# A change to a kernel

A Trainium2 kernel in raw Bass. Each change is traced through the code before it is run; then its result is given, and at the end why.

## The inputs

From the reference program:

~~~python
D_MODEL = 1024
BATCH = 1
SEQ = 256
DEPTH = 2
GRID_W = 64
CTX_LEN = 256
EPS = 1e-6
N_MOD = 9
DN_HEADS = 4
DN_HEAD_DIM = 128
DN_WIDTH = DN_HEADS * DN_HEAD_DIM
CONV_WIDTH = 3
DN_CHUNK = 64
DIFF_HEADS = 4
DIFF_QK_DIM = 64
DIFF_V_DIM = 2 * DIFF_QK_DIM
DIFF_WIDTH = DIFF_HEADS * DIFF_V_DIM
Q_BLOCK = 128
ROPE_BASE = 10000.0
RET_HEADS = 8
RET_KEY_DIM = D_MODEL // RET_HEADS
RET_VALUE_DIM = 2 * RET_KEY_DIM
RET_V_WIDTH = RET_HEADS * RET_VALUE_DIM
RET_CHUNK = 64
D_FF = 2816
N_AB_LAYERS = (DEPTH + 1) // 2
N_RET_LAYERS = DEPTH // 2
AB_SIZES = [DN_WIDTH] * 4 + [2 * DN_HEADS] * 2 + [DIFF_WIDTH] * 3
AB_IN = sum(AB_SIZES)
RET_SIZES = [RET_HEADS * RET_KEY_DIM] * 2 + [RET_V_WIDTH] * 2
RET_IN = sum(RET_SIZES)
kernel_name = "hybrid_deltanet_diffattn_retention_macaron_dit"
F32 = jnp.float32
~~~

The reference program's inputs, by name, type and shape:

~~~text
x: float32 [1, 256, 1024]
c: float32 [1, 1024]
ctx: float32 [1, 256, 1024]
c_ctx: float32 [1024]
ada_w: float32 [2, 1024, 9216]
ada_b: float32 [2, 9216]
norm_w: float32 [2, 3, 1024]
final_norm_w: float32 [1024]
ffn_w_in: float32 [2, 2, 1024, 5632]
ffn_w_out: float32 [2, 2, 2816, 1024]
ab_w_in: float32 [1, 1024, 3600]
ab_conv_w: float32 [1, 3, 1536]
dn_A_log: float32 [1, 2, 4]
dn_dt_bias: float32 [1, 2, 4]
dn_norm_w: float32 [1, 128]
diff_lambda: float32 [1, 4, 64]
diff_subln_w: float32 [1, 128]
ab_w_out: float32 [1, 1024, 1024]
ret_w_in: float32 [1, 1024, 6144]
ret_decay_logit: float32 [1, 2, 8]
ret_w_out: float32 [1, 2048, 1024]
~~~

## The kernel

This version passes the check below. Parts that the changes do not touch are left out, as marked.

~~~python
import math
import numpy as np
import concourse.bass as bass
from concourse import mybir
F32 = mybir.dt.float32
F32R = mybir.dt.float32r
BF16 = mybir.dt.bfloat16
ALU = mybir.AluOpType
ACT = mybir.ActivationFunctionType
AX = mybir.AxisListType
P = 128
D = 1024
KD = D // P
SEQ = 256
T = 2 * SEQ
NT = T // P
# ... lines 17 to 19 left out
DNH, DFH, RH = 4, 4, 8
# ... lines 21 to 23 left out
CTX, LAT = slice(0, SEQ), slice(SEQ, T)
NEG = -1.0e30
LEVELS = 7
C_ID, C_ONE, C_TRIF, C_TRIB, C_CUTF, C_CUTB, C_ROTD, C_ROTR = range(8)
C_COSD, C_SIND = 8 * P, 8 * P + SEQ
NCONST = 8 * P + 2 * SEQ
def constants():
# ... lines 31 to 46 left out
    inv = f32(10000.0) ** (-np.arange(0, axis, 2, dtype=f32) / f32(axis))
    tok = np.arange(SEQ)
    row, col = (tok // 64).astype(f32), (tok % 64).astype(f32)
    ang = np.zeros((P, SEQ), f32)
    for p in range(P):
# ... lines 52 to 63 stand in the diff
    ret = [np.asarray(t, f32).reshape(2, P, SEQ).transpose(1, 0, 2).reshape(P, 2 * SEQ) for t in tables]
    invr = f32(10000.0) ** (-np.linspace(0.0, 1.0, 64, dtype=f32))
    angr = np.concatenate([invr, invr])[:, None] * tok[None, :].astype(f32)
    ret = np.concatenate(ret + [np.cos(angr), np.sin(angr)], axis=1).astype(f32)
    return const.astype(f32), levels, ret
class Tally:
    def __init__(self, sem):
        self.sem, self.n, self.i, self.k = sem, 0, 0, 0
    def inc(self, instruction, by=1):
        instruction.then_inc(self.sem, by)
        self.n += by
# ... lines 75 to 77 left out
        self.i, self.k, self.at = i, k, self.n
    def wait_by(self, eng):
        eng.wait_ge(self.sem, self.now())
# ... lines 81 to 84 left out
def stages(names):
    return {name: n + 1 for n, name in enumerate(names)}
def build(nc, a):
    sems = {}
    def sem(name):
        if name not in sems:
            sems[name] = nc.alloc_semaphore(name)
        return sems[name]
# ... lines 93 to 95 left out
    def put(name, shape, dt=F32, at=None):
        size = int(np.prod(shape[1:])) * (2 if dt == BF16 else 4)
        if at is None:
            at = cursor[0]
            cursor[0] += (size + 31) // 32 * 32
            assert cursor[0] <= end, (name, cursor[0], end)
        return nc.alloc_sbuf_tensor_at(name, shape, dt, offset=at), at
    x, _ = put("x", [P, KD, T])
    h_hi, at_h = put("h_hi", [P, KD, T], F32R)
    h_lo, _ = put("h_lo", [P, KD, T], F32R)
# ... lines 106 to 112 left out
    silu_c, _ = put("silu_c", [P, 2, D])
    ada_product, _ = put("ada_product", [P, D], BF16)
    at_r = cursor[0]
    cursor[0] += 72 * 1024
    sil, at_sil = put("sil", [P, 2, T])
    prod, at_prod = put("prod", [P, 2, T])
    const, _ = put("const", [P, NCONST])
    mcol, _ = put("mcol", [P, 2, NADA])
    mbias, _ = put("mbias", [P, NADA])
    norm_g, _ = put("norm_g", [P, 7, KD])
    mod, _ = put("mod", [P, 6, 3, 2, KD])
    mod_tmp, _ = put("mod_tmp", [P, 2, KD])
    conv_w, _ = put("conv_w", [P, 12, 3])
    vecs, _ = put("vecs", [P, 8])
    gate_in, _ = put("gate_in", [P, 2, 32])
    small, _ = put("small", [P, 512])
    hid_hi, _ = put("hid_hi", [P, FA, T], F32R, at=at_r)
    hid_lo, _ = put("hid_lo", [P, FA, T], F32R, at=at_r + FA * T * 4)
    ada0, _ = put("ada0", [P, KD, D], at=at_r)
    c_cols = small[:, 440:440 + 2 * KD]
    KB = 1024
    dn, _ = put("dn", [P, 4, DNH, T], at=at_r)
    df, _ = put("df", [P, 3 * DFH, T], at=at_r + 32 * KB)
    df_v, _ = put("df_v", [P, NT, DFH, P], at=at_r + 56 * KB)
    df_o, _ = put("df_o", [P, NT, DFH, P], at=at_r + 64 * KB)
# ... lines 138 to 151 stand in the diff
    df_sq, _ = put("df_sq", [P, NT * DFH, P], at=at_r)
    y_df, _ = put("y_df", [P, DFH, T], at=at_h + 24 * KB)
    rq, _ = put("rq", [P, RH, SEQ], at=at_r)
    rk, _ = put("rk", [P, RH, T], at=at_r + 8 * KB)
    rv, _ = put("rv", [P, NT, 2 * D], at=at_r + 24 * KB)
    rg, _ = put("rg", [P, 16, SEQ], at=at_r + 56 * KB)
    ry_hi, _ = put("ry_hi", [P, 16, SEQ], F32R, at=at_r + 56 * KB)
    ry_lo, _ = put("ry_lo", [P, 16, SEQ], F32R, at=at_r + 8 * KB)
    rc, _ = put("rc", [P, 12 * SEQ], at=at_ada)
# ... lines 161 to 164 left out
    r_square, _ = put("r_square", [P, 2 * SEQ], at=at_h + 28 * KB)
    ps = nc.alloc_psum_tensor("ps", [P, 8, 512], F32)
    NRM = 4
    def c_(i):
        return const[:, i * P:(i + 1) * P]
    ident, ones = c_(C_ID), c_(C_ONE)
    def over(ap, n):
        return ap.unsqueeze(1).to_broadcast([P, n, ap.shape[1]])
    def spread(ap, n):
        return ap.unsqueeze(2).to_broadcast([P, ap.shape[1], n])
    runs = []
    def run(name, n, elems, source):
        s0 = sum(r[2] for r in runs)
# ... lines 178 to 203 left out
    R = {r[0]: r for r in runs}
    STEPS = sum(r[2] for r in runs)
    ELEMS = [r[3] for r in runs for _ in range(r[2])]
    def walk(eng, name, body, tallies=(), skip=0):
        _, s0, n, _, _ = R[name]
# ... lines 209 to 254 left out
        for part, nf in (("a", FA), ("b", FB)):
# ... lines 256 to 258 left out
    ADA_SHIFT = KD
    ADA_START = 2 * KD
    c_loaded, x_loaded = sem("c_loaded"), sem("x_loaded")
    ada0_ready, ada0_done = [sem(f"ada0_ready{k}") for k in range(KD)], sem("ada0_done")
    def sp_program(sp):
# ... lines 264 to 267 left out
        sp.dma_start(const[:], a["const"]).then_inc(x_loaded, 16)
# ... lines 269 to 277 left out
        for name, s0, n, elems, source in runs:
# ... lines 279 to 283 left out
            first = 0
            if s0 == 0:
                load(0, 0, 0, wait=False)
                load(1, 1, 1, wait=False)
                first = 2
# ... lines 289 to 302 left out
    def pool_program(pool):
        def tile(t, slot, wait=True):
            if wait:
                pool.wait_ge(ada_dot, 2 * t - 2)
            index = t if isinstance(t, int) and t < ADA_SHIFT else t - ADA_START + ADA_SHIFT
# ... lines 308 to 310 left out
            tile(t, t % 2, wait=t >= 2)
        for t in range(2):
            pool.wait_ge(ada_dot, 2 * (ADA_SHIFT - 1 + t))
            tile(ADA_START + t, t, wait=False)
# ... lines 315 to 321 stand in the diff
        pool_retention(pool)
    def split_hi(act, s, slot, elems):
        act.wait_ge(raw_ready[slot], 8 * (s - slot) + 16)
        if not (isinstance(s, int) and s < 2):
            act.wait_ge(step_done, s - 1)
        act.activation(w_hi[slot][:, 0:elems], w_raw[slot][:, 0:elems], ACT.Copy).then_inc(hi_ready, 1)
    def act_up(act, name, cols):
        n = cols.stop - cols.start
        def body(s, slot, r, ahead):
# ... lines 331 to 335 left out
            act.activation(hid_hi[:, bass.ds(r, 1), cols].rearrange("p a n -> p (a n)"), prod[:, slot, 0:n],
                           ACT.Copy).then_inc(hidden_hi, 1)
# ... lines 338 to 357 left out
    warm_root, _ = put("warm_root", [P, 1])
    warmed = sem("warmed")
    def act_down_norm(act, name, norm, cols):
        s0 = R[name][1]
# ... lines 362 to 369 left out
    def act_root(act, norm, t0, scale):
        k = norms.index(norm)
        act.wait_ge(ssq_done, sums_before(norm) + (KD if norm == "n00" else 1))
        act.activation(norm_columns(norm, t0, 0), ps[:, NRM, t0:NT], ACT.Sqrt, bias=vecs[:, 2:3],
                       scale=scale).then_inc(root_done, 1)
# ... lines 375 to 442 left out
    order_v = Tally(sem("vector_order"))
# ... lines 444 to 477 left out
        total = streams[-1][1].stop - streams[0][1].start
# ... lines 479 to 507 left out
        order_v.inc(dve.scalar_tensor_tensor(out=mod[:, k, 0], in0=mod_tmp[:], scalar=1.0,
                                             in1=over(norm_g[:, k, :], 2), op0=ALU.add, op1=ALU.mult))
# ... lines 510 to 520 left out
        first = 320 + 16 * norms.index(norm) + at
# ... lines 522 to 621 left out
    def products(pe, out, slot, off, nk, rhs_hi, rhs_lo, first=True, last=True):
# ... lines 623 to 653 left out
        s0 = R[name][1]
# ... lines 655 to 675 left out
    def pe_rstd(pe, norm, t0):
        pe.wait_ge(inverse_done, norms.index(norm) + 1)
        inverse = norm_columns(norm, 0, 8)
# ... lines 679 to 683 left out
        for part, nf in (("a", FA), ("b", FB)):
# ... lines 685 to 688 left out
    def tensor_program(pe):
# ... lines 690 to 694 left out
        for k in range(KD):
            pe.wait_ge(ada0_ready[k], 16)
            for n in range(KD):
                mm = pe.matmul(ps[:, 5, 2 * n:2 * n + 2], ada0[:, k, n * P:(n + 1) * P],
                               c_cols[:, 2 * k:2 * k + 2], start=k == 0 and n == 0, stop=k == KD - 1,
                               skip_group_check=True)
# ... lines 701 to 709 left out
        pe_down(pe, "about", KD, lambda k: h_hi[:, k, :], lambda k: h_lo[:, k, :], ALL, norm="n02",
                ready=about_ready)
# ... lines 712 to 717 left out
        pe_down(pe, "retout", 16, lambda k: ry_hi[:, k, :], lambda k: ry_lo[:, k, :], LAT, norm="n12", t0=2,
                ready=lambda k: pe.wait_ge(r_lo, k // 2 + 1))
# ... lines 720 to 724 left out
    S_Z_END = R["about"][1]
    ab_turned, ab_placed = sem("ab_turned"), sem("ab_placed")
    gates, _ = put("gates", [P, 12, 32])
    ab_tok, G_Y, G_ABS, G_EXP, G_S, G_S2, G_POLY, G_OUT = (gates[:, n, :] for n in range(8))
    log_decay, beta, g_tmp = gates[:, 8, :], gates[:, 9, :], gates[:, 10, :]
# ... lines 730 to 737 stand in the diff
    at_mixed = [put(f"at_mixed{i}", [P, T], at=at_r + (8 + 2 * i) * KB)[0] for i in range(2)]
    at_turned = [put(f"at_turned{i}", [P, T], at=at_r + (12 + 2 * i) * KB)[0] for i in range(2)]
    abs_ready, exp_ready = sem("abs_ready"), sem("exp_ready")
# ... lines 741 to 760 left out
        order_v.inc(dve.scalar_tensor_tensor(out=p, in0=p, scalar=1.0, in1=s, op0=ALU.add, op1=ALU.mult))
        order_v.inc(dve.tensor_scalar(ab, y, 0.0, None, ALU.max))
        order_v.wait_by(dve)
        order_v.inc(dve.scalar_tensor_tensor(out=out, in0=p, scalar=2.0, in1=ab, op0=ALU.mult, op1=ALU.add))
        order_v.wait_by(dve)
    def act_softplus(act, n, use):
        act.wait_ge(abs_ready, use)
        act.activation(G_EXP[:, 0:n], G_ABS[:, 0:n], ACT.Exp, scale=-1.0).then_inc(exp_ready, 1)
# ... lines 769 to 816 left out
        for kt in range(nk // P):
# ... lines 818 to 824 left out
        for kt in range(nk // P):
# ... lines 826 to 903 left out
    conv_center, conv_out = sem("conv_center"), sem("conv_out")
    gate_exp, gates_ready = sem("gate_exp"), sem("gates_ready")
# ... lines 906 to 908 left out
    k_tok_done, v_tok_done = sem("k_tok_done"), sem("v_tok_done")
    k_back, k_feat_done = sem("k_back"), sem("k_feat_done")
# ... lines 911 to 1001 left out
    df_turned, df_placed = sem("df_turned"), sem("df_placed")
# ... lines 1003 to 1027 left out
    def act_turn_df(act):
        for t in range(NT):
            act.wait_ge(df_turned, t + 1)
            act.activation(y_df[:, :, t * P:(t + 1) * P], ps[:, (7, 4)[t % 2], :].rearrange("p (h d) -> p h d", h=4),
                           ACT.Copy, scale=vecs[:, 1:2]).then_inc(df_placed, 1)
    def pe_qk_sums(pe):
        pe.wait_ge(qk_squared, 1)
        for w in range(2):
            for t in range(NT):
                for h in range(DNH):
                    col = 16 * w + 4 * t + h
# ... lines 1039 to 1041 left out
    def pe_turn_kv(pe):
        pe.wait_ge(acc_free, S_Z_END + 2)
        pe.wait_ge(qk_inverse, 1)
        for t in range(NT):
            tt = slice(t * P, (t + 1) * P)
            if t >= 2:
                pe.wait_ge(k_tok_done, t - 1)
                pe.wait_ge(v_tok_done, t - 1)
# ... lines 1050 to 1058 left out
    def pe_turn_back(pe, t):
        pe.wait_ge(k_tok_done, t + 1)
        if t >= 2:
            pe.wait_ge(k_feat_done, t - 1)
# ... lines 1063 to 1065 left out
    def act_turn_kv(act):
        act_turn_df(act)
        act.dma_start(levels[:], a["levels"]).then_inc(levels_ready, 16)
        for t in range(NT + 1):
            if t < NT:
                act.wait_ge(v_turned_dn, t + 1)
                act.activation(v_tok[:, t].rearrange("p h d -> p (h d)"), ps[:, 2 + t % 2, :], ACT.Copy) \
                   .then_inc(v_tok_done, 1)
            if t:
                act.wait_ge(k_back, t)
                act.activation(dn[:, 1, :, (t - 1) * P:t * P],
                               ps[:, 6 - t % 2, :].rearrange("p (h d) -> p h d", h=4), ACT.Copy).then_inc(k_feat_done, 1)
        act.wait_ge(acc_free, S_Z_END + 2)
        act_silu_z(act, 1)
    def dve_turn_kv(dve):
        for t in range(NT):
# ... lines 1082 to 1304 stand in the diff
    o_heads = dn_o[:].rearrange("p t h d -> p (t h) d")
    o_stat = [small[:, 112 + 16 * n:128 + 16 * n] for n in range(3)]
# ... lines 1307 to 1313 stand in the diff
        act.activation(warm_root[:], vecs[:, 2:3], ACT.Sqrt).then_inc(warmed, 1)
        deltanet_done(act)
        def split(c):
            act.activation(h_hi[:, c, :], y_chunk(c), ACT.Copy).then_inc(y_hi_done, 1)
# ... lines 1318 to 1322 left out
        act.activation(o_stat[1], o_stat[0], ACT.Sqrt, bias=vecs[:, 2:3], scale=1.0 / P).then_inc(o_rooted, 1)
# ... lines 1324 to 1328 left out
    def dve_merge(dve):
        deltanet_done(dve)
        def split(c):
            dve.wait_ge(y_hi_done, c + 1)
            dve.tensor_tensor(h_lo[:, c, :], y_chunk(c), h_hi[:, c, :].bitcast(F32), ALU.subtract).then_inc(y_lo_done, 1)
# ... lines 1334 to 1346 left out
        for half in range(2):
            hh = slice(8 * half, 8 * half + 8)
            dve.tensor_tensor(o_heads[:, hh], o_heads[:, hh], spread(o_stat[2][:, hh], P), ALU.mult).then_inc(o_scaled, 1)
# ... lines 1350 to 1418 left out
    lg, _ = put("lg", [P, 32])
    rs, _ = put("rs", [P, 2, 6])
# ... lines 1421 to 1423 left out
    r_turned, r_gated, r_hi, r_lo = (sem(f"ret_{n}") for n in ("turned", "gated", "hi", "lo"))
# ... lines 1425 to 1569 left out
        for name, out, total in (("retq", q_out, 0), ("retk", k_out, 4)):
# ... lines 1571 to 1668 left out
    const, levels, ret = constants()
# ... lines 1670 to 1705 left out
~~~

## The check

Each version is built for the chip and then run in the instruction-level simulator with its race detector on. The run must end, and the outputs must be finite and agree with the reference within bounds. A version can fail by a data race, a semaphore race, a deadlock, NaN or inf, wrong values, a read of memory that it has not written, or a refusal by the build. The simulator fills memory that was never written with NaN and refuses most reads of bytes that still belong to an earlier tile.

## Change 1, to the kernel above

~~~diff
--- before.py
+++ after.py
@@ -52,12 +52,12 @@
         q = p % 64
         ang[p] = (row if q < 32 else col) * inv[q % 16]
     const = np.concatenate([np.asarray(b, f32) for b in blocks] + [np.cos(ang), np.sin(ang)], axis=1)
-    levels = np.zeros((2, LEVELS, P, P), f32)
+    levels = np.zeros((LEVELS, P, P), f32)
     for s in range(LEVELS):
         b = 1 << s
         m = ((n // (2 * b)) == (j // (2 * b))) & ((n // b) % 2 == 1) & ((j // b) % 2 == 0)
-        levels[0, s], levels[1, s] = m, m.T
-    levels = np.ascontiguousarray(levels.transpose(2, 0, 1, 3).reshape(P, 2 * LEVELS * P))
+        levels[s] = m | m.T
+    levels = np.ascontiguousarray(levels.transpose(1, 0, 2).reshape(P, LEVELS * P))
     ii = np.arange(SEQ)[None, :].astype(f32)
     jj = np.arange(SEQ)[:, None].astype(f32)
     tables = [np.abs(ii - jj), (jj <= ii), (jj >= ii), SEQ + ii - jj, SEQ - ii + jj]
@@ -138,14 +138,29 @@
     k_tok, _ = put("k_tok", [P, NT, DNH, P], at=at_r + 32 * KB)
     v_tok, _ = put("v_tok", [P, NT, DNH, P], at=at_r + 40 * KB)
     dn_sq, _ = put("dn_sq", [P, 2, DNH, T], at=at_r + 48 * KB)
-    gram_t, delta_t, sys_t, cut_t, inv_n, inv_t, xbuf, v_new, state, k_stage = ([None, None] for _ in range(10))
-    spots = [at_r + 48 * KB + 2 * KB * i for i in range(8)] + [at_h + 2 * KB * i for i in range(12)]
+    decay, coup, cut, xb, nrm, trn, turned, k_decay, eg, q_eg = ([None, None] for _ in range(10))
+    state, v_new, resid = ([None, None] for _ in range(3))
+    spots = [at_r + (48 + 2 * i) * KB for i in range(8)] + [at_h + 2 * KB * i for i in range(12)]
+    for c in range(2):
+        s0 = spots[10 * c:10 * c + 10]
+        decay[c], _ = put(f"decay{c}", [P, 2, DNH, P], at=s0[0])
+        nrm[c], _ = put(f"inv{c}", [P, 2, DNH, P], at=s0[2])
+        k_decay[c], _ = put(f"k_decay{c}", [P, 2, DNH, P], at=s0[2])
+        trn[c], _ = put(f"inv_t{c}", [P, 2, DNH, P], at=s0[4])
+        coup[c], _ = put(f"coup{c}", [P, DNH, P], at=s0[6])
+        cut[c], _ = put(f"cut{c}", [P, DNH, P], at=s0[7])
+        xb[c], _ = put(f"xbuf{c}", [P, DNH, P], at=s0[8])
+        turned[c], _ = put(f"turned{c}", [P, DNH, P], at=s0[9])
+        eg[c], _ = put(f"grown{c}", [P, 2, DNH, P], at=at_ring + (0, 16)[c] * KB + 4 * KB)
+        q_eg[c], _ = put(f"q_grown{c}", [P, 2, DNH, P], at=(at_sil, at_prod)[c])
     for d in range(2):
-        for buf, name in ((delta_t, "decay_t"), (gram_t, "qk_t"), (sys_t, "sys_t"), (cut_t, "cut_t"),
-                          (inv_n, "inv"), (inv_t, "inv_t"), (xbuf, "xbuf"), (v_new, "v_new"),
-                          (state, "state"), (k_stage, "k_stage")):
-            buf[d], _ = put(f"{name}{d}", [P, DNH, P], at=spots.pop(0))
-    levels, _ = put("levels", [P, 2 * LEVELS * P], at=at_r + 64 * KB)
+        state[d], _ = put(f"state{d}", [P, DNH, P], at=at_ring - 16 * KB + (4 + 2 * d) * KB)
+        v_new[d], _ = put(f"v_new{d}", [P, DNH, P], at=at_ring - 8 * KB + (4 + 2 * d) * KB)
+        resid[d], _ = put(f"resid{d}", [P, DNH, P], at=at_ring + 8 * KB + (4 + 2 * d) * KB)
+    levels, _ = put("levels", [P, LEVELS * P], at=at_r + 64 * KB)
+    g_sums, _ = put("g_sums", [P, 3, 32], at=at_r + 68 * KB)
+    g_rest, _ = put("g_rest", [P, 2, 32], at=at_r + 68 * KB + 512)
+    g_exps, _ = put("g_exps", [P, 2, 32], at=at_r + 69 * KB)
     dn_o, _ = put("dn_o", [P, NT, DNH, P], at=at_r + 16 * KB)
     y_dn, _ = put("y_dn", [P, DNH, T], at=at_r)
     o_sq, _ = put("o_sq", [P, NT * DNH, P], at=at_r + 8 * KB)
@@ -315,7 +330,6 @@
         with pool.Fori(0, (ADA_BEFORE_DN - ADA_START - 2) // 2) as i:
             for b in range(2):
                 tile(ADA_START + 2 + 2 * i + b, b)
-        pool_deltanet(pool)
         with pool.Fori(0, (NADA - ADA_BEFORE_DN) // 2) as i:
             for b in range(2):
                 tile(ADA_BEFORE_DN + 2 * i + b, b)
@@ -730,8 +744,6 @@
     ab_raw, _ = put("ab_raw", [P, NT, 16])
     qk_inv = small[:, 460:492].rearrange("p (w t h) -> p w t h", w=2, t=NT)
     qk_root = small[:, 16:48].rearrange("p (w t h) -> p w t h", w=2, t=NT)
-    dsm, _ = put("dsm", [P, 2, 6, 4])
-    la_stage, _ = put("la_stage", [P, 2, 4])
     attn_s, _ = put("attn_s", [P, 6])
     attn_n, _ = put("attn_n", [P, 2, 12])
     at_probs = [put(f"at_probs{i}", [P, 2, T], at=at_r + 4 * KB * i)[0] for i in range(2)]
@@ -1082,223 +1094,310 @@
             dve.wait_ge(k_turned, t + 1)
             dve.tensor_tensor(k_tok[:, t], ps[:, t % 2, :].rearrange("p (h d) -> p h d", h=4),
                               spread(qk_inv[:, 1, t, :], P), ALU.mult).then_inc(k_tok_done, 1)
-        for d in range(2):
-            dve.memset(state[d][:], 0.0).then_inc(dn_dve[d], 1)
-    inverse = [f"{n}{l}" for l in range(1, LEVELS) for n in ("X", "TU")]
-    PE_ST = stages(["G", "KK", "QK", "X0"] + inverse + ["W", "V", "O", "S"])
-    ACT_ST = stages(["GC", "EG", "EL", "EC", "DEC", "DC"] + [f"X{l}" for l in range(1, LEVELS)] + ["WN"])
-    dve_stages = (["CUT", "DSUB", "SYS", "M0", "U0", "T0", "M1"]
-                  + [f"{n}{l + 1 if n == 'M' else l}" for l in range(1, LEVELS - 1) for n in ("M", "T", "U")]
-                  + ["KEG", "QE", "KDEC", "U6", "VN", "OUT", "ST"])
-    dve_stages.insert(dve_stages.index("U1") + 1, "QKM")
-    DVE_COUNT = len(dve_stages)
-    DVE_ST = stages(["START"] + dve_stages)
-    dn_pe = [sem(f"dn_products{d}") for d in range(2)]
-    dn_act = [sem(f"dn_scalar{d}") for d in range(2)]
-    dn_dve = [sem(f"dn_vector{d}") for d in range(2)]
-    staged = [sem(f"dn_staged{d}") for d in range(2)]
+    INV_PE = stages(["G", "KK", "QK", "X0"] + [f"{n}{l}" for l in range(1, LEVELS - 1) for n in "XCT"]
+                    + [f"X{LEVELS - 1}", f"T{LEVELS - 1}"])
+    INV_ACT = stages(["DEC", "EG", "FILL"] + [f"{n}{l}" for l in range(1, LEVELS) for n in "QX"])
+    INV_DVE = stages(["ARG", "SYS", "M0", "N0", "T0", "M1"]
+                     + ["M2", "N1", "T1", "GRAM", "M3", "N2", "T2", "QE", "M4", "N3", "T3", "KE",
+                        "M5", "N4", "T4", "M6", "N5", "T5", "T6", "KD"])
+    RUNS = [(s, b) for s in range(2) for b in range(2)]
+    def first(s, b):
+        return s == 0 and b == 0
+    def last(s, b):
+        return s == 1 and b == 1
+    ST_PE = stages([f"{n}{s}{b}" for s, b in RUNS for n in ("KS", "V", "O", "S")
+                    if not (n == "KS" and first(s, b)) and not (n == "S" and last(s, b))])
+    ST_DVE = stages([f"{n}{s}{b}" for s, b in RUNS for n in ("R", "VN", "OUT", "ST")
+                     if not (n == "R" and first(s, b)) and not (n == "ST" and last(s, b))
+                     and not (n == "OUT" and b == 0)])
+    iv_pe, iv_act, iv_dve = ([sem(f"dn_{n}{c}") for c in range(2)] for n in ("products", "scalar", "vector"))
+    st_pe, st_act, st_dve = ([sem(f"dn_scan_{n}{d}") for d in range(2)] for n in ("products", "scalar", "vector"))
+    g_summed, g_read, g_ready, g_grown = (sem(f"dn_g_{n}") for n in ("summed", "read", "ready", "grown"))
     CUTS, TRIS = (C_CUTF, C_CUTB), (C_TRIF, C_TRIB)
-    LAST = (P - 1, 0)
-    def need(eng, which, table, d, it, stage):
-        eng.wait_ge(which[d], it * (DVE_COUNT if table is DVE_ST else len(table)) + table[stage])
-    def chunk(d, stream, b):
-        return 2 * stream + (b if d == 0 else 1 - b)
+    def inv(eng, which, table, c, s, stage):
+        eng.wait_ge(which[c], s * len(table) + table[stage])
+    def scan(eng, which, table, d, stage):
+        eng.wait_ge(which[d], table[stage])
+    def chunk(d, s, b):
+        return 2 * s + (b if d == 0 else 1 - b)
     def heads(buf):
         return buf[:].rearrange("p h d -> p (h d)")
-    def joined(ap, l, side):
-        return ap.rearrange("p (n s b) -> p n s b", s=2, b=1 << l)[:, :, side, :]
+    def crossed(buf, l, h=None, other=False):
+        ap, w = buf[:], 1 << l
+        dims = [[P, DNH], [2, P // 2]] if l == 0 else [[2 * w, (DNH if h is None else 1) * P // (2 * w)]]
+        dims = [list(ap.ap[0])] + dims + [[DNH * P + (-w if other else w), 2]] + ([[1, w]] if l else [])
+        return bass.AP(ap.tensor, (w if other else 0) + (0 if h is None else P * h), dims)
+    def parted(ap, l):
+        if l == 0:
+            return ap.rearrange("p (h m s) -> p h m s", h=DNH, s=2)
+        return ap.rearrange("p (m s r) -> p m s r", s=2, r=1 << l)
+    ident_parted = bass.AP(const[:].tensor, C_ID * P, [list(const[:].ap[0]), [0, DNH], [2, P // 2], [1, 2]])
+    ident_other = bass.AP(const[:].tensor, C_ID * P + 1, [list(const[:].ap[0]), [0, DNH], [2, P // 2], [-1, 2]])
     def bank(n, d):
-        return ps[:, 2 * n + d, :]
+        return ps[:, 4 * d + n, :]
     def bank4(n, d):
         return bank(n, d).rearrange("p (h d) -> p h d", h=4)
-    def pool_deltanet(pool):
-        pool.wait_ge(k_feat_done, NT)
-        pool.wait_ge(gates_ready, 1)
-        for stream in range(2):
-            for b in range(2):
-                it = 2 * stream + b
-                for d in range(2):
-                    tt = chunk(d, stream, b)
-                    if it:
-                        need(pool, dn_pe, PE_ST, d, it - 1, "QK")
-                    pool.tensor_copy(k_stage[d][:], dn[:, 1, :, bass.ds(tt * P, P)]).then_inc(staged[d], 1)
-                    pool.tensor_copy(la_stage[:, d, :], log_decay[:, bass.ds(tt * 8 + 4 * d, 4)]).then_inc(staged[d], 1)
+    def both(ap):
+        return ap.unsqueeze(1).to_broadcast([P, 2, DNH, P])
+    def gate4(buf, tt, d):
+        return buf[:, tt * 8 + 4 * d:tt * 8 + 4 * d + 4]
+    def gate8(buf, tt):
+        return buf[:, tt * 8:tt * 8 + 8].rearrange("p (d h) -> p d h", d=2).unsqueeze(3).to_broadcast([P, 2, DNH, P])
     def pe_deltanet(pe):
+        pe.wait_ge(df_placed, NT)
+        pe.wait_ge(gates_ready, 1)
+        for n, m in enumerate((C_TRIF, C_TRIB, C_ONE)):
+            mm = pe.matmul(ps[:, 7, n * 32:(n + 1) * 32], c_(m), log_decay, start=True, stop=True)
+        mm.then_inc(g_summed, 1)
         pe.wait_ge(qk_inverse, 1)
         pe.wait_ge(k_feat_done, NT)
-        with pe.Fori(0, 2) as stream:
+        pe.wait_ge(k_tok_done, NT)
+        pe.wait_ge(v_tok_done, NT)
+        for s in range(2):
+            pe_invert(pe, s)
             for b in range(2):
-                it = 2 * stream + b
+                pe_scan(pe, s, b)
+    def pe_invert(pe, s):
+        for c in range(2):
+            tt = 2 * s + c
+            if s == 1:
                 for d in range(2):
-                    pe.wait_ge(staged[d], 2 * it + 2)
+                    scan(pe, st_dve, ST_DVE, d, "OUT01")
+                    scan(pe, st_dve, ST_DVE, d, "ST01")
+            for d in range(2):
+                for h in range(DNH):
+                    col = tt * 8 + 4 * d + h
+                    mm = pe.matmul(bank(d, c)[:, h * P:(h + 1) * P], log_decay[:, col:col + 1].to_broadcast([P, P]),
+                                   c_(TRIS[d]), start=True, stop=True)
+            mm.then_inc(iv_pe[c], 1)
+            k = [dn[:, 1, h, tt * P:(tt + 1) * P] for h in range(DNH)]
+            for h in range(DNH):
+                mm = pe.matmul(bank(2, c)[:, h * P:(h + 1) * P], k[h], k[h], start=True, stop=True)
+            mm.then_inc(iv_pe[c], 1)
+            if c == 1 and s == 0:
+                pe.wait_ge(g_read, 1)
+            for h in range(DNH):
+                mm = pe.matmul(bank(3, c)[:, h * P:(h + 1) * P], k[h], dn[:, 0, h, tt * P:(tt + 1) * P],
+                               start=True, stop=True)
+            mm.then_inc(iv_pe[c], 1)
+        for c in range(2):
+            inv(pe, iv_act, INV_ACT, c, s, "EG")
+            inv(pe, iv_dve, INV_DVE, c, s, "M0")
+            for h in range(DNH):
+                mm = pe.transpose(bank(0, c)[:, h * P:(h + 1) * P], cut[c][:, h, :], ident)
+            mm.then_inc(iv_pe[c], 1)
+        for l in range(1, LEVELS):
+            for c in range(2):
+                inv(pe, iv_act, INV_ACT, c, s, "FILL")
+                inv(pe, iv_dve, INV_DVE, c, s, f"N{l - 1}")
+                inv(pe, iv_dve, INV_DVE, c, s, f"M{l}")
+                for h in range(DNH):
+                    mm = pe.matmul(bank(0, c)[:, h * P:(h + 1) * P], cut[c][:, h, :], crossed(nrm[c], l, h),
+                                   start=True, stop=True)
+                mm.then_inc(iv_pe[c], 1)
+            for c in range(2):
+                inv(pe, iv_act, INV_ACT, c, s, f"X{l}")
+                if l < LEVELS - 1:
                     for h in range(DNH):
-                        pe.matmul(bank(0, d)[:, h * P:(h + 1) * P], la_stage[:, d, h:h + 1].to_broadcast([P, P]),
-                                  c_(TRIS[d]), start=True, stop=True)
-                    pe.matmul(bank(1, d)[:, 0:4], c_(TRIS[d]), la_stage[:, d, :], start=True, stop=True) \
-                      .then_inc(dn_pe[d], 1)
-                for d in range(2):
-                    need(pe, dn_dve, DVE_ST, d, it, "START")
-                    for h in range(DNH):
-                        mm = pe.matmul(bank(2, d)[:, h * P:(h + 1) * P], k_stage[d][:, h, :], k_stage[d][:, h, :],
+                        mm = pe.matmul(bank(1, c)[:, h * P:(h + 1) * P], turned[c][:, h, :], xb[c][:, h, :],
                                        start=True, stop=True)
-                    mm.then_inc(dn_pe[d], 1)
-                    for h in range(DNH):
-                        mm = pe.matmul(bank(3, d)[:, h * P:(h + 1) * P], k_stage[d][:, h, :],
-                                       dn[:, 0, h, bass.ds(chunk(d, stream, b) * P, P)], start=True, stop=True)
-                    mm.then_inc(dn_pe[d], 1)
-                for l in range(LEVELS):
+                    mm.then_inc(iv_pe[c], 1)
+                for h in range(DNH):
+                    mm = pe.matmul(bank(2, c)[:, h * P:(h + 1) * P], xb[c][:, h, :], turned[c][:, h, :],
+                                   start=True, stop=True)
+                mm.then_inc(iv_pe[c], 1)
+    def pe_scan(pe, s, b):
+        step = f"{s}{b}"
+        before = f"{(2 * s + b - 1) // 2}{(b + 1) % 2}"
+        if b == 0:
+            for c in range(2):
+                inv(pe, iv_dve, INV_DVE, c, s, "T6")
+        if not first(s, b):
+            for d in range(2):
+                c = chunk(d, s, b) % 2
+                scan(pe, st_dve, ST_DVE, d, "ST" + before)
+                inv(pe, iv_dve, INV_DVE, c, s, "KE")
+                for h in range(DNH):
+                    mm = pe.matmul(bank(0, d)[:, h * P:(h + 1) * P], eg[c][:, d, h, :], state[d][:, h, :],
+                                   start=True, stop=True)
+                mm.then_inc(st_pe[d], 1)
+            for d in range(2):
+                c = chunk(d, s, b) % 2
+                if b == 1:
+                    scan(pe, st_act, ST_ACT, d, f"OUT{s}0")
+                else:
+                    scan(pe, st_dve, ST_DVE, d, "OUT" + before)
+                for h in range(DNH):
+                    pe.matmul(bank(2, d)[:, h * P:(h + 1) * P], q_eg[c][:, d, h, :], state[d][:, h, :],
+                              start=h == 0, stop=False, skip_group_check=True)
+        for d in range(2):
+            tt = chunk(d, s, b)
+            if not first(s, b):
+                scan(pe, st_dve, ST_DVE, d, "R" + step)
+            for h in range(DNH):
+                r = v_tok[:, tt, h, :] if first(s, b) else resid[d][:, h, :]
+                mm = pe.matmul(bank(1, d)[:, h * P:(h + 1) * P], trn[tt % 2][:, 1 - d, h, :], r, start=True, stop=True)
+            mm.then_inc(st_pe[d], 1)
+        for d in range(2):
+            c = chunk(d, s, b) % 2
+            scan(pe, st_dve, ST_DVE, d, "VN" + step)
+            for h in range(DNH):
+                mm = pe.matmul(bank(2, d)[:, h * P:(h + 1) * P], decay[c][:, d, h, :], v_new[d][:, h, :],
+                               start=first(s, b), stop=True, skip_group_check=True)
+            mm.then_inc(st_pe[d], 1)
+            if not last(s, b):
+                inv(pe, iv_dve, INV_DVE, c, s, "KD")
+                for h in range(DNH):
+                    mm = pe.matmul(bank(3, d)[:, h * P:(h + 1) * P], k_decay[c][:, d, h, :], v_new[d][:, h, :],
+                                   start=True, stop=True)
+                mm.then_inc(st_pe[d], 1)
+    ST_ACT = stages(["OUT00", "OUT10"])
+    def act_deltanet(act):
+        act.wait_ge(g_ready, 1)
+        act.activation(g_exps[:], g_rest[:], ACT.Exp).then_inc(g_grown, 1)
+        for s in range(2):
+            for c in range(2):
+                if s == 1:
                     for d in range(2):
-                        need(pe, dn_dve, DVE_ST, d, it, "M0" if l == 0 else "M1" if l == 1 else f"U{l - 1}")
-                        for h in range(DNH):
-                            out = bank(0, d)[:, h * P:(h + 1) * P]
-                            if l == 0:
-                                mm = pe.transpose(out, cut_t[d][:, h, :], ident)
-                            else:
-                                mm = pe.matmul(out, cut_t[d][:, h, :], inv_n[d][:, h, :], start=True, stop=True)
-                        mm.then_inc(dn_pe[d], 1)
-                    for d in range(2):
-                        if l == 0:
-                            continue
-                        need(pe, dn_act, ACT_ST, d, it, f"X{l}")
-                        for h in range(DNH):
-                            if l < LEVELS - 1:
-                                pe.matmul(joined(bank4(1, d)[:, h], l, d), inv_t[d][:, h, :],
-                                          joined(xbuf[d][:, h], l, d), start=True, stop=True)
-                            mm = pe.matmul(joined(bank4(2, d)[:, h], l, 1 - d), xbuf[d][:, h, :],
-                                           joined(inv_t[d][:, h], l, 1 - d), start=True, stop=True)
-                        mm.then_inc(dn_pe[d], 1)
-                for d in range(2):
-                    need(pe, dn_dve, DVE_ST, d, it, "U6")
-                    for h in range(DNH):
-                        mm = pe.matmul(bank(0, d)[:, h * P:(h + 1) * P], inv_n[d][:, h, :], inv_t[d][:, h, :],
-                                       start=True, stop=True)
-                    mm.then_inc(dn_pe[d], 1)
-                for d in range(2):
-                    tt = chunk(d, stream, b)
-                    need(pe, dn_act, ACT_ST, d, it, "WN")
-                    for h in range(DNH):
-                        out = bank(1, d)[:, h * P:(h + 1) * P]
-                        pe.matmul(out, inv_t[d][:, h, :], v_tok[:, bass.ds(tt, 1), h, :].rearrange("p a d -> p (a d)"),
-                                  start=True, stop=False)
-                        mm = pe.matmul(out, xbuf[d][:, h, :], state[d][:, h, :], start=False, stop=True)
-                    mm.then_inc(dn_pe[d], 1)
-                for d in range(2):
-                    need(pe, dn_dve, DVE_ST, d, it, "VN")
-                    for h in range(DNH):
-                        out = bank(2, d)[:, h * P:(h + 1) * P]
-                        pe.matmul(out, cut_t[d][:, h, :], state[d][:, h, :], start=True, stop=False)
-                        mm = pe.matmul(out, gram_t[d][:, h, :], v_new[d][:, h, :], start=False, stop=True)
-                    mm.then_inc(dn_pe[d], 1)
-                    for h in range(DNH):
-                        mm = pe.matmul(bank(3, d)[:, h * P:(h + 1) * P], sys_t[d][:, h, :], v_new[d][:, h, :],
-                                       start=True, stop=True)
-                    mm.then_inc(dn_pe[d], 1)
-    def act_deltanet(act):
-        with act.Fori(0, 2) as stream:
-            for b in range(2):
-                it = 2 * stream + b
-                for d in range(2):
-                    s = dsm[:, d]
-                    need(act, dn_pe, PE_ST, d, it, "G")
-                    need(act, dn_dve, DVE_ST, d, it, "START")
-                    act.activation(s[:, 0], bank(1, d)[:, 0:4], ACT.Copy).then_inc(dn_act[d], 1)
-                    act.activation(heads(v_new[d]), bank(0, d), ACT.Exp).then_inc(dn_act[d], 1)
-                    act.activation(s[:, 4], bank4(0, d)[:, :, LAST[d]], ACT.Exp).then_inc(dn_act[d], 1)
-                    need(act, dn_act, ACT_ST, d, it, "GC")
-                    act.activation(s[:, 1], s[:, 0], ACT.Exp).then_inc(dn_act[d], 1)
-                for d in range(2):
-                    s = dsm[:, d]
-                    need(act, dn_dve, DVE_ST, d, it, "CUT")
-                    act.activation(heads(delta_t[d]), heads(delta_t[d]), ACT.Exp).then_inc(dn_act[d], 1)
-                    need(act, dn_dve, DVE_ST, d, it, "DSUB")
-                    act.activation(s[:, 3], s[:, 2], ACT.Exp).then_inc(dn_act[d], 1)
-                for l in range(1, LEVELS):
-                    for d in range(2):
-                        need(act, dn_pe, PE_ST, d, it, f"X{l}")
-                        act.activation(heads(xbuf[d]), bank(0, d), ACT.Copy).then_inc(dn_act[d], 1)
-                for d in range(2):
-                    need(act, dn_pe, PE_ST, d, it, "W")
-                    act.activation(heads(xbuf[d]), bank(0, d), ACT.Copy, scale=-1.0).then_inc(dn_act[d], 1)
+                        scan(act, st_pe, ST_PE, d, "S01")
+                inv(act, iv_dve, INV_DVE, c, s, "ARG")
+                flat = decay[c][:].rearrange("p d h n -> p (d h n)")
+                act.activation(flat, flat, ACT.Exp).then_inc(iv_act[c], 1)
+                act.activation(eg[c][:].rearrange("p d h n -> p (d h n)"),
+                               ps[:, 4 * c:4 * c + 2, :].rearrange("p b n -> p (b n)"), ACT.Exp).then_inc(iv_act[c], 1)
+            for c in range(2):
+                act.activation(crossed(nrm[c], 0, other=True), ident_other, ACT.Copy)
+                act.activation(crossed(trn[c], 0, other=True), ident_other, ACT.Copy).then_inc(iv_act[c], 1)
+            for l in range(1, LEVELS):
+                for c in range(2):
+                    inv(act, iv_dve, INV_DVE, c, s, f"T{l - 1}")
+                    if l == 1:
+                        inv(act, iv_act, INV_ACT, c, s, "FILL")
+                    act.activation(parted(heads(turned[c]), l), crossed(trn[c], l), ACT.Copy).then_inc(iv_act[c], 1)
+                for c in range(2):
+                    inv(act, iv_pe, INV_PE, c, s, f"X{l}")
+                    act.activation(heads(xb[c]), bank(0, c), ACT.Copy).then_inc(iv_act[c], 1)
+            for d in range(2):
+                scan(act, st_pe, ST_PE, d, f"O{s}0")
+                act.activation(dn_o[:, chunk(d, s, 0)].rearrange("p h d -> p (h d)"), bank(2, d), ACT.Copy) \
+                   .then_inc(st_act[d], 1)
     def dve_deltanet(dve):
         dve.wait_ge(levels_ready, 16)
-        with dve.Fori(0, 2) as stream:
+        dve.wait_ge(g_summed, 1)
+        dve.tensor_copy(g_sums[:], ps[:, 7, 0:96].rearrange("p (w n) -> p w n", w=3)).then_inc(g_read, 1)
+        dve.wait_ge(g_read, 1)
+        for d in range(2):
+            rest, g, total = (ap.rearrange("p (t d h) -> p t d h", t=NT, d=2)[:, :, d, :]
+                              for ap in (g_rest[:, 0], g_sums[:, d], g_sums[:, 2]))
+            dve.tensor_tensor(rest, total, g, ALU.subtract)
+        dve.tensor_copy(g_rest[:, 1], g_sums[:, 2]).then_inc(g_ready, 1)
+        dve.wait_ge(conv_out, 8)
+        for s in range(2):
+            dve_invert(dve, s)
             for b in range(2):
-                it = 2 * stream + b
-                def beta_of(d, h):
-                    return beta[:, bass.ds(chunk(d, stream, b) * 8 + 4 * d + h, 1)]
-                for d in range(2):
-                    s = dsm[:, d]
-                    need(dve, dn_act, ACT_ST, d, it, "EL")
+                dve_scan(dve, s, b)
+    def dve_invert(dve, s):
+        def mask(c, l):
+            dve.tensor_tensor(cut[c][:], coup[c][:], over(levels[:, l * P:(l + 1) * P], 4), ALU.mult) \
+               .then_inc(iv_dve[c], 1)
+        for c in range(2):
+            inv(dve, iv_pe, INV_PE, c, s, "G")
+            for d in range(2):
+                for h in range(DNH):
+                    col = (2 * s + c) * 8 + 4 * d + h
+                    op = dve.scalar_tensor_tensor(out=decay[c][:, d, h, :], in0=bank4(d, c)[:, h, :],
+                                                  scalar=g_sums[:, d, col:col + 1], in1=c_(CUTS[d]),
+                                                  op0=ALU.subtract, op1=ALU.min)
+            op.then_inc(iv_dve[c], 1)
+        for c in range(2):
+            tt = 2 * s + c
+            inv(dve, iv_act, INV_ACT, c, s, "DEC")
+            order_v.inc(dve.tensor_tensor(coup[c][:], decay[c][:, 1], spread(gate4(beta, tt, 1), P), ALU.mult))
+            order_v.wait_by(dve)
+            for h in range(DNH):
+                op = dve.scalar_tensor_tensor(out=coup[c][:, h, :], in0=decay[c][:, 0, h, :],
+                                              scalar=gate4(beta, tt, 0)[:, h:h + 1], in1=coup[c][:, h, :],
+                                              op0=ALU.mult, op1=ALU.add)
+            order_v.inc(op)
+            order_v.wait_by(dve)
+            inv(dve, iv_pe, INV_PE, c, s, "KK")
+            dve.tensor_tensor(coup[c][:], coup[c][:], bank4(2, c), ALU.mult).then_inc(iv_dve[c], 1)
+            inv(dve, iv_dve, INV_DVE, c, s, "SYS")
+            mask(c, 0)
+        for c in range(2):
+            inv(dve, iv_pe, INV_PE, c, s, "X0")
+            dve.tensor_tensor(crossed(nrm[c], 0), ident_parted, parted(bank(0, c), 0), ALU.subtract).then_inc(iv_dve[c], 1)
+            inv(dve, iv_dve, INV_DVE, c, s, "M0")
+            dve.tensor_tensor(crossed(trn[c], 0), ident_parted, parted(heads(cut[c]), 0), ALU.subtract) \
+               .then_inc(iv_dve[c], 1)
+        for c in range(2):
+            inv(dve, iv_dve, INV_DVE, c, s, "T0")
+            mask(c, 1)
+        for l in range(1, LEVELS - 1):
+            for c in range(2):
+                inv(dve, iv_pe, INV_PE, c, s, f"X{l}")
+                mask(c, l + 1)
+            for c in range(2):
+                tt = 2 * s + c
+                inv(dve, iv_pe, INV_PE, c, s, f"C{l}")
+                if l > 1:
+                    inv(dve, iv_dve, INV_DVE, c, s, f"N{l - 1}")
+                else:
+                    inv(dve, iv_act, INV_ACT, c, s, "FILL")
+                    inv(dve, iv_dve, INV_DVE, c, s, "T0")
+                part = crossed(nrm[c], l)
+                dve.tensor_tensor(part, part, parted(bank(1, c), l), ALU.subtract).then_inc(iv_dve[c], 1)
+                inv(dve, iv_pe, INV_PE, c, s, f"T{l}")
+                part = crossed(trn[c], l)
+                dve.tensor_tensor(part, part, parted(bank(2, c), l), ALU.subtract).then_inc(iv_dve[c], 1)
+                if l == 1:
+                    inv(dve, iv_pe, INV_PE, c, s, "QK")
+                    dve.tensor_tensor(decay[c][:].rearrange("p d h n -> p d (h n)"),
+                                      decay[c][:].rearrange("p d h n -> p d (h n)"),
+                                      bank(3, c).unsqueeze(1).to_broadcast([P, 2, DNH * P]), ALU.mult) \
+                       .then_inc(iv_dve[c], 1)
+                if l == 2:
+                    inv(dve, iv_act, INV_ACT, c, s, "EG")
+                    dve.tensor_tensor(q_eg[c][:], both(dn[:, 0, :, tt * P:(tt + 1) * P]), eg[c][:], ALU.mult) \
+                       .then_inc(iv_dve[c], 1)
+                if l == 3:
+                    inv(dve, iv_dve, INV_DVE, c, s, "QE")
+                    dve.tensor_tensor(eg[c][:], both(dn[:, 1, :, tt * P:(tt + 1) * P]), eg[c][:], ALU.mult) \
+                       .then_inc(iv_dve[c], 1)
+        for c in range(2):
+            inv(dve, iv_pe, INV_PE, c, s, "T6")
+            part = crossed(trn[c], LEVELS - 1)
+            dve.tensor_tensor(part, part, parted(bank(2, c), LEVELS - 1), ALU.subtract).then_inc(iv_dve[c], 1)
+        dve.wait_ge(g_grown, 1)
+        for c in range(2):
+            tt = 2 * s + c
+            dve.tensor_tensor(k_decay[c][:], both(k_tok[:, tt]), gate8(g_exps[:, 0], tt), ALU.mult).then_inc(iv_dve[c], 1)
+    def dve_scan(dve, s, b):
+        step = f"{s}{b}"
+        if not first(s, b):
+            for d in range(2):
+                scan(dve, st_pe, ST_PE, d, "KS" + step)
+                dve.tensor_tensor(resid[d][:], v_tok[:, chunk(d, s, b)], bank4(0, d), ALU.subtract).then_inc(st_dve[d], 1)
+        for d in range(2):
+            scan(dve, st_pe, ST_PE, d, "V" + step)
+            dve.tensor_tensor(v_new[d][:], bank4(1, d), spread(gate4(beta, chunk(d, s, b), d), P), ALU.mult) \
+               .then_inc(st_dve[d], 1)
+        for d in range(2):
+            tt = chunk(d, s, b)
+            if b == 1:
+                scan(dve, st_pe, ST_PE, d, "O" + step)
+                scan(dve, st_act, ST_ACT, 1 - d, f"OUT{s}0")
+                dve.tensor_tensor(dn_o[:, tt], dn_o[:, tt], bank4(2, d), ALU.add).then_inc(st_dve[d], 1)
+            if not last(s, b):
+                scan(dve, st_pe, ST_PE, d, "S" + step)
+                if first(s, b):
+                    dve.tensor_copy(state[d][:], bank4(3, d)).then_inc(st_dve[d], 1)
+                else:
                     for h in range(DNH):
-                        last = dve.scalar_tensor_tensor(out=delta_t[d][:, h, :], in0=bank4(0, d)[:, h, :],
-                                                        scalar=s[:, 0, h:h + 1], in1=c_(CUTS[d]),
-                                                        op0=ALU.subtract, op1=ALU.min)
-                    last.then_inc(dn_dve[d], 1)
-                    dve.tensor_tensor(s[:, 2], bank4(0, d)[:, :, LAST[d]], s[:, 0], ALU.subtract).then_inc(dn_dve[d], 1)
-                for d in range(2):
-                    need(dve, dn_act, ACT_ST, d, it, "DEC")
-                    need(dve, dn_pe, PE_ST, d, it, "KK")
-                    for h in range(DNH):
-                        last = dve.scalar_tensor_tensor(out=sys_t[d][:, h, :], in0=bank4(2, d)[:, h, :],
-                                                        scalar=beta_of(d, h), in1=delta_t[d][:, h, :],
-                                                        op0=ALU.mult, op1=ALU.mult)
-                    last.then_inc(dn_dve[d], 1)
-                    need(dve, dn_dve, DVE_ST, d, it, "SYS")
-                    dve_mask(dve, d, 0)
-                    need(dve, dn_dve, DVE_ST, d, it, "M0")
-                    dve.tensor_tensor(inv_t[d][:], over(ident, 4), cut_t[d][:], ALU.subtract).then_inc(dn_dve[d], 1)
-                    need(dve, dn_pe, PE_ST, d, it, "X0")
-                    dve.tensor_tensor(inv_n[d][:], over(ident, 4), bank4(0, d), ALU.subtract).then_inc(dn_dve[d], 1)
-                    need(dve, dn_dve, DVE_ST, d, it, "U0")
-                    dve_mask(dve, d, 1)
-                for l in range(1, LEVELS - 1):
-                    for d in range(2):
-                        need(dve, dn_pe, PE_ST, d, it, f"X{l}")
-                        dve_mask(dve, d, l + 1)
-                    for d in range(2):
-                        need(dve, dn_pe, PE_ST, d, it, f"TU{l}")
-                        n, t = joined(heads(inv_n[d]), l, d), joined(heads(inv_t[d]), l, 1 - d)
-                        dve.tensor_tensor(n, n, joined(bank(1, d), l, d), ALU.subtract).then_inc(dn_dve[d], 1)
-                        dve.tensor_tensor(t, t, joined(bank(2, d), l, 1 - d), ALU.subtract).then_inc(dn_dve[d], 1)
-                        if l == 1:
-                            need(dve, dn_pe, PE_ST, d, it, "QK")
-                            dve.tensor_tensor(heads(gram_t[d]), bank(3, d), heads(delta_t[d]), ALU.mult) \
-                               .then_inc(dn_dve[d], 1)
-                for d in range(2):
-                    s, tt = dsm[:, d], chunk(d, stream, b)
-                    kt = k_tok[:, bass.ds(tt, 1)].rearrange("p a h d -> p (a h) d")
-                    need(dve, dn_pe, PE_ST, d, it, "X6")
-                    need(dve, dn_act, ACT_ST, d, it, "DC")
-                    dve.tensor_tensor(inv_n[d][:], kt, spread(s[:, 1], P), ALU.mult).then_inc(dn_dve[d], 1)
-                    dve.tensor_tensor(cut_t[d][:], dn[:, 0, :, bass.ds(tt * P, P)], v_new[d][:], ALU.mult) \
-                       .then_inc(dn_dve[d], 1)
-                    dve.tensor_tensor(sys_t[d][:], kt, spread(s[:, 3], P), ALU.mult).then_inc(dn_dve[d], 1)
-                    need(dve, dn_pe, PE_ST, d, it, "TU6")
-                    t = joined(heads(inv_t[d]), LEVELS - 1, 1 - d)
-                    dve.tensor_tensor(t, t, joined(bank(2, d), LEVELS - 1, 1 - d), ALU.subtract).then_inc(dn_dve[d], 1)
-                for d in range(2):
-                    tt = chunk(d, stream, b)
-                    need(dve, dn_pe, PE_ST, d, it, "V")
-                    dve.tensor_tensor(v_new[d][:], bank4(1, d), spread(beta[:, bass.ds(tt * 8 + 4 * d, 4)], P),
-                                      ALU.mult).then_inc(dn_dve[d], 1)
-                for d in range(2):
-                    tt = chunk(d, stream, b)
-                    o = dn_o[:, bass.ds(tt, 1)].rearrange("p a h d -> p (a h) d")
-                    need(dve, dn_pe, PE_ST, d, it, "O")
-                    if b == 0:
-                        dve.tensor_copy(o, bank4(2, d)).then_inc(dn_dve[d], 1)
-                    else:
-                        need(dve, dn_dve, DVE_ST, 1 - d, it - 1, "OUT")
-                        dve.tensor_tensor(o, o, bank4(2, d), ALU.add).then_inc(dn_dve[d], 1)
-                    need(dve, dn_pe, PE_ST, d, it, "S")
-                    for h in range(DNH):
-                        last = dve.scalar_tensor_tensor(out=state[d][:, h, :], in0=state[d][:, h, :],
-                                                        scalar=dsm[:, d, 4, h:h + 1], in1=bank4(3, d)[:, h, :],
-                                                        op0=ALU.mult, op1=ALU.add)
-                    last.then_inc(dn_dve[d], 1)
-    def dve_mask(dve, d, l):
-        m = levels[:, (d * LEVELS + l) * P:(d * LEVELS + l + 1) * P]
-        dve.tensor_tensor(cut_t[d][:], sys_t[d][:], over(m, 4), ALU.mult).then_inc(dn_dve[d], 1)
+                        op = dve.scalar_tensor_tensor(out=state[d][:, h, :], in0=state[d][:, h, :],
+                                                      scalar=gate4(g_exps[:, 1], tt, d)[:, h:h + 1],
+                                                      in1=bank4(3, d)[:, h, :], op0=ALU.mult, op1=ALU.add)
+                    op.then_inc(st_dve[d], 1)
     o_squared, o_summed, o_rooted, o_scaled = (sem(f"dn_out_{n}") for n in ("squared", "summed", "rooted", "scaled"))
     o_turned, o_gated = sem("dn_out_turned"), sem("dn_out_gated")
     y_hi_done, y_lo_done = sem("y_hi_done"), sem("y_lo_done")
@@ -1307,7 +1406,8 @@
     q_scale = qk_inv[:, 0].rearrange("p t h -> p (t h)")
     def deltanet_done(eng):
         for d in range(2):
-            eng.wait_ge(dn_dve[d], 4 * DVE_COUNT + 1)
+            eng.wait_ge(st_dve[d], len(ST_DVE))
+            eng.wait_ge(st_act[d], len(ST_ACT))
     def y_chunk(c):
         return y_df[:, c, :] if c < DFH else y_dn[:, c - DFH, :]
     def act_merge(act):
~~~

### Trace

1. Hunks in order.
- Constants: `levels` becomes one symmetric mask per level, `[P, 7*P]`.
- Buffers: per-chunk `decay`, `nrm`/`k_decay` (same bytes), `trn`, `coup`, `cut`, `xb`, `turned` on `spots`; `eg`, `state`, `v_new`, `resid` relative to `at_ring`; `q_eg` on `sil`/`prod`; `g_sums`, `g_rest`, `g_exps` at `at_r` + 68..69 KB.
- `pool_deltanet` call removed; `dsm`, `la_stage` removed.
- Main hunk: `state` memsets removed; semaphores `iv_*`, `st_*`, `g_*`; `bank(n, d)` becomes `4*d+n`; hand-built `crossed`; new PE, ACT, DVE programs.
- `deltanet_done` waits on `st_dve`, `st_act`.

2. Space. `levels` is 3584 bytes from 64 KB and ends at 67.5 KB; `g_sums` 384 bytes at 68 KB, `g_rest` 256 at +512, `g_exps` 256 at 69 KB: disjoint, inside the 72 KB. Chunk 0 uses `at_r`+48..64 KB and `at_h`+0..4 KB; chunk 1 `at_h`+4..24 KB, ending where `y_df` begins. The lines defining `at_ring` and the ring's users are left out, so overlap of `eg`, `state`, `v_new`, `resid` with live ring slots cannot be judged.

3. Stage counts. Per chunk and stream PE increments G, KK, QK, X0, then X, C, T for l=1..5, X6, T6: 21, as `INV_PE`. ACT: DEC, EG, FILL, Q and X six times: 15. DVE order: ARG, SYS, M0, N0, T0, M1, M2, N1, T1, GRAM, M3, N2, T2, QE, M4, N3, T3, KE, M5, N4, T4, M6, N5, T5, T6, KD: 26, equal to the table. `ST_PE` 3+4+4+3 = 14; `ST_DVE` 00: VN, ST; 01: R, VN, OUT, ST; 10: R, VN, ST; 11: R, VN, OUT: 12. The emission order matches.

4. Does every scan wait name an existing stage? `before` for (0,1) is "00", for (1,0) "01", for (1,1) "10". "OUT"+before is used only at (1,0): "OUT01" exists. "ST10" exists. Each `iv_*` and `st_*` semaphore has one incrementing engine.

5. `crossed` bounds. l=1, h given, on `[P,2,4,128]`: dims `[4,32],[512,2],[1,2]`, 128 elements, largest offset 384+124+512+1 = 1021 < 1024. `other=True`, l=0: offset 1, `[128,4],[2,64],[511,2]`: plane 0 odd columns, plane 1 even columns; `crossed(...,0)` with step 512 gives plane 0 even and plane 1 even.
 With `other=False` the step is `DNH*P + w` = 513, which corrects the line above: plane 0 even, plane 1 odd. For l=1 the step is 514, largest offset 384+124+514+1 = 1023, in range. FILL and N0/T0 together cover every element, disjointly. All later steps stay inside the row. `ident_other` (offset 1, step -1) supplies the odd column, then the even one, matching the destination.

6. PSUM at the start. The G sums go to bank 7 columns 0..95 after `df_placed >= NT`, which covers `act_turn_df`'s reads of banks 7 and 4. Three non-accumulating groups, so cleared bits cost nothing. QK of chunk 1 writes bank 7 only after `g_read`. Banks 0..3, 5, 6 are released by `k_tok_done`, `v_tok_done`, `k_feat_done`.

7. Banks 0,1 (c=0) hold G. DVE reads them in ARG; ACT reads them in EG after waiting for ARG, so the two readers never overlap. X0 overwrites bank 0 after "EG" and "M0". X1 waits "N0". X2 overwrites bank 0 read by ACT X1: PE waited for ACT "X1" before C1. T1 overwrites bank 2 read by SYS: PE waited "M1", later on the same semaphore. C2 overwrites bank 1 after "N1". T2 overwrites bank 2 read by DVE T1: PE waits ACT "X2", which follows Q2 on `iv_act`, and Q2 waited for DVE "T1". That chain closes it.

8. `cut`. `mask(c,1)` overwrites after "T0" and PE "X0" (waited before N0). `mask(c,l+1)` waits PE "X{l}". `xb` rewritten at ACT X{l+1}: waits PE X{l+1}, which counts past C{l}, T{l}. `turned` rewritten at Q{l+1}: waits DVE T{l}, which waited PE T{l}. DVE T{l} rewrites `trn` read by Q{l}: PE T{l} waited ACT X{l}.

9. Same-engine reads on DVE. `g_sums` read after `g_read`. N{l} waits N{l-1}. T{l} reads `trn` written by T{l-1} without its own wait for l>1, but PE T{l} descends from Q{l}, which waited T{l-1}. The `coup` sequence has `order_v` waits. GRAM rewrites `decay[c]` after "SYS" was waited. KD writes over `nrm[c]`: PE X6 read it, covered by the wait on PE "T6"; DVE's N5 write is covered since X6 waited "N5". `g_ready` is attached to the last of three DVE writes of `g_rest`; the Trainium skill, "PSUM — Partial Sum Buffer", states the VectorE queue is strict FIFO, and the passing style of tallying only the last op relies on the counter; the same page does not state completion order for VectorE, so this stays a residual doubt shared with ARG and ST.

10. First FILL. ACT writes `nrm[c]`, `trn[c]` at s=0 over `dn_sq` and `h_hi` bytes after waiting "ARG", which descends from PE G, after `qk_inverse`. At s=1 ACT waits PE "S01", the last reader of `k_decay` and, by count, of `trn`, `decay`, `eg`; KD's write precedes S01 through PE's wait "KD". DVE ARG at s=1 rewrites `decay` after PE G of s=1; matmuls complete in program order per "TensorE: Matmul & The Clock Gate", so the O01 reads are done.

11. Scan banks. Step 00: V writes banks 1 and 5 after "T6" of both chunks; O writes banks 2, 6 likewise; S writes banks 3, 7 after GRAM (before T6). Step 01: KS on bank 0 (ACT X6 read, waited earlier). Bank 2 is rewritten after `st_act` "OUT00". The first matmul has `start=h == 0`: bits of the bank clear, h=1..3 overwrite disjoint columns, the O matmuls with `start=False` accumulate; no other `start` hits bank 2 in between. V01 rewrites bank 1 after "R01", past VN00. S01 on bank 3 after "ST00". At s=1, G rewrites banks after "OUT01" and "ST01".

12. Step 10: q_eg matmuls wait "OUT01", and bank 2 was last read by DVE T6 of s=1, waited at b==0. `v_new` rewritten at VN01 after PE V01, past O00 and S00. `state` rewritten at ST01 after S01, past KS01 and the `q_eg` matmuls. `state` is first written by the copy at 00, so the memset is not needed. `dn_o` add waits the other direction's "OUT{s}0": chunk(0,s,1) = chunk(1,s,0), consistent. `dn_o` lies on `dn[:, 2]`, v, released by `v_tok_done` through PE.

13. Values. `coup` = (β0·decay0 + β1·decay1)·KK; each decay is zero outside its triangle and the diagonal is removed by the masks. At level l forward needs columns of side 0 from plane 0, backward side 1 from plane 1, which is what `crossed` selects; the two directions occupy disjoint rows of X, so one product serves both. `trn` holds forward in side-1 columns, i.e. plane 1, and V reads `trn[...][:, 1 - d]`. Is `turned` for C right? Rows of X that are nonzero for side-0 columns are side-1 rows, so lhsT needs partitions j in side 1 and output rows i in side 1; `turned` column i in side 1 comes from plane 1, the forward transpose. Consistent. Residual `v - (k·eg)ᵀ state` times the inverse equals the former V + W sum. `g_rest[:,0]` = total − cumulative; `g_rest[:,1]` = total.

14. Removed pool block. Its waits `gates_ready`, `k_feat_done` reappear on PE. The pool's later `tile` DMAs are paced by `ada_dot`; their destination is left out. DVE reads `beta` after `g_summed`, past `gates_ready`. `conv_out >= 8` presumably guards `sil`/`prod`; its increments are not printed.

15. No printed line yields a certain fault: counts agree, banks and aliases are ordered, the algebra holds. The riskiest new accesses are ACT's EG write to `eg` and the writes of `state`, `v_new`, `resid` into ring-relative bytes, whose previous users are not printed; among printed lines the riskiest is T2 on bank 2, closed by `inv(act, iv_dve, INV_DVE, c, s, f"T{l - 1}")`. The forecast is a pass, with a data race on the ring bytes as the main alternative.

Verdict before the run: it passes the check (chance of passing: 62 in 100).

### Result

The version passed the check. It also gave the right result on a Trainium2 chip.

## Why change 1 passed

A near version failed with a data race:

~~~text
PsumBankConflict: PSUM bank conflict (core 0): DVE READ(ps) and the earlier Activation READ(ps) both use PSUM bank 0, partitions 0-31, and nothing orders them: the earlier instruction is Activation instruction #279 and engine DVE is only synchronized with Activation instructions through #277.
Prior Instruction I-1771 : ACT Activation wait:S[dn_products0]>=1 out=[dt.float32@grown0_91_set:[[1024, 128], [1, 1024]]] in=[dt.float32@ps_set:[[4096, 128], [1, 1024]], 0, 1, 0] func=ActivationFunctionType.Exp  update:S[dn_scalar0]++1
[cut]
~~~

From that version to this one:

~~~diff
--- before.py
+++ after.py
@@ -1097,5 +1097,5 @@
     INV_PE = stages(["G", "KK", "QK", "X0"] + [f"{n}{l}" for l in range(1, LEVELS - 1) for n in "XCT"]
                     + [f"X{LEVELS - 1}", f"T{LEVELS - 1}"])
-    INV_ACT = stages(["EG", "DEC", "FILL"] + [f"{n}{l}" for l in range(1, LEVELS) for n in "QX"])
+    INV_ACT = stages(["DEC", "EG", "FILL"] + [f"{n}{l}" for l in range(1, LEVELS) for n in "QX"])
     INV_DVE = stages(["ARG", "SYS", "M0", "N0", "T0", "M1"]
                      + ["M2", "N1", "T1", "GRAM", "M3", "N2", "T2", "QE", "M4", "N3", "T3", "KE",
@@ -1261,11 +1261,9 @@
                     for d in range(2):
                         scan(act, st_pe, ST_PE, d, "S01")
-                inv(act, iv_pe, INV_PE, c, s, "G")
-                act.activation(eg[c][:].rearrange("p d h n -> p (d h n)"),
-                               ps[:, 4 * c:4 * c + 2, :].rearrange("p b n -> p (b n)"), ACT.Exp).then_inc(iv_act[c], 1)
-            for c in range(2):
                 inv(act, iv_dve, INV_DVE, c, s, "ARG")
                 flat = decay[c][:].rearrange("p d h n -> p (d h n)")
                 act.activation(flat, flat, ACT.Exp).then_inc(iv_act[c], 1)
+                act.activation(eg[c][:].rearrange("p d h n -> p (d h n)"),
+                               ps[:, 4 * c:4 * c + 2, :].rearrange("p b n -> p (b n)"), ACT.Exp).then_inc(iv_act[c], 1)
             for c in range(2):
                 act.activation(crossed(nrm[c], 0, other=True), ident_other, ACT.Copy)
@@ -1333,4 +1331,6 @@
             dve.tensor_tensor(crossed(trn[c], 0), ident_parted, parted(heads(cut[c]), 0), ALU.subtract) \
                .then_inc(iv_dve[c], 1)
+        for c in range(2):
+            inv(dve, iv_dve, INV_DVE, c, s, "T0")
             mask(c, 1)
         for l in range(1, LEVELS - 1):
@@ -1362,4 +1362,5 @@
                        .then_inc(iv_dve[c], 1)
                 if l == 3:
+                    inv(dve, iv_dve, INV_DVE, c, s, "QE")
                     dve.tensor_tensor(eg[c][:], both(dn[:, 1, :, tt * P:(tt + 1) * P]), eg[c][:], ALU.mult) \
                        .then_inc(iv_dve[c], 1)
~~~

The weakest place is the pair of PSUM banks that hold the G products, `bank(d, c)`: banks 0 and 1 for chunk 0, banks 4 and 5 for chunk 1. Two engines read them: VectorE in the eight ARG ops (`in0=bank4(d, c)[:, h, :]`) and ScalarE in the `Exp` into `eg[c]`. The deciding rule is from the Trainium skill, "PSUM — Partial Sum Buffer": two engines on one bank and quadrant at once collide, reads against reads included. The message applies the same rule.

The line that keeps it right is `inv(act, iv_dve, INV_DVE, c, s, "ARG")`. It stands ahead of both activations on ScalarE's queue, so the bank read starts only after ARG is signalled. `INV_ACT` lists "DEC" before "EG" to match. VectorE next reads the bank after PE "X0", which waits for "EG". The removed code ordered the readers the other way, with `need(dve, dn_act, ACT_ST, d, it, "EL")`.

In the near version the `Exp` waited only on PE stages, "G" and, at `s == 1`, "S01": I-1771 shows `wait:S[dn_products0]>=1`, writing `grown0`. The VectorE read of bank 0 is cut from the message; the ARG ops of chunk 0 are the only VectorE reads of bank 0 that nothing puts after this `Exp`, since they too wait only on "G" while N0 comes after "X0". By the skill page such an overlap raises an error or gives wrong reads on a chip; no run of that version on a chip is shown. The two other additions in the diff, the waits on "T0" and "QE", order VectorE against its own earlier reads of `cut[c]` and `eg[c]` and do not touch this pair.

The trace in hindsight. The forecast was right. Step 7 decided it: EG reads the G banks after the wait on "ARG". Step 15 ranked T2 on bank 2 as riskiest among printed lines; the near version failed on the pair closed in step 7.

Step 5 first gave "`[512,2]`" and "1021"; the step is 514 and the largest offset 384+124+514+1 = 1023, as the step itself corrected. The counts 21, 15, 26, 14 and 12 hold.

Steps 2, 12 (`dn[:, 2]` as v), 13 (triangle constants) and 14 (`conv_out`) rested on left-out lines. The run shows no race on the ring bytes or on `g_rest`. The chip's right result agrees without proving VectorE completion order.

To carry over. When a change gives a PSUM bank two readers on different engines, check that one reader waits for the other; both waiting on the matmul that filled the bank leaves them unordered, and read against read on one bank and quadrant collides.
